# A change to a kernel

A Trainium2 kernel in Tile for eight cores. Each change is traced through the code before it is run; then its result is given, and at the end why.

## The inputs

From the reference program:

~~~python
D_MODEL = 1024
BATCH = 1
SEQ = 2048
DEPTH = 1
N_META = 16
GRID_W = 64
HEAD_DIM = 128
N_Q_HEADS = 4
N_KV_HEADS = 2
Q_GROUP = N_Q_HEADS // N_KV_HEADS
ATTN_W = N_Q_HEADS * HEAD_DIM
KV_W = N_KV_HEADS * HEAD_DIM
N_FOURIER_GROUPS = 4
FOURIER_GROUP_W = 128
FOURIER_W = N_FOURIER_GROUPS * FOURIER_GROUP_W
MIX_W = ATTN_W + FOURIER_W
IN_PROJ_W = ATTN_W + 2 * KV_W + FOURIER_W
D_FF = 4 * D_MODEL
Q_BLOCK = 128
ROPE_THETA = 10000.0
ROPE_AXIS_DIM = HEAD_DIM // 2
RMS_EPS = 1e-6
kernel_name = 'hymba_axial_gqa_fnet_encoder_block'
_drawn_inputs = setup_float32
def setup_float32(seed: int = 0) -> dict:
    key = jax.random.key(0)
    ks = jax.random.split(key, 16)
    f32 = jnp.float32
    def gain(k, shape):
        return 1.0 + 0.02 * jax.random.normal(k, shape, f32)
    x = jax.random.normal(ks[0], (BATCH, SEQ, D_MODEL), f32)
    meta_tokens = jax.random.normal(ks[1], (N_META, D_MODEL), f32)
    g_mix = gain(ks[2], (DEPTH, D_MODEL))
    w_in = jax.random.normal(ks[3], (DEPTH, D_MODEL, IN_PROJ_W), f32) * D_MODEL ** -0.5
    g_q = gain(ks[4], (DEPTH, HEAD_DIM))
    g_k = gain(ks[5], (DEPTH, HEAD_DIM))
    w_fourier = jax.random.normal(ks[6], (DEPTH, N_FOURIER_GROUPS, FOURIER_GROUP_W, FOURIER_GROUP_W), f32) * FOURIER_GROUP_W ** -0.5
    g_attn_out = gain(ks[7], (DEPTH, ATTN_W))
    g_fourier_out = gain(ks[8], (DEPTH, FOURIER_W))
    w_out = jax.random.normal(ks[9], (DEPTH, MIX_W, D_MODEL), f32) * MIX_W ** -0.5
    g_mlp = gain(ks[10], (DEPTH, D_MODEL))
    w_up = jax.random.normal(ks[11], (DEPTH, D_MODEL, D_FF), f32) * D_MODEL ** -0.5
    w_down = jax.random.normal(ks[12], (DEPTH, D_FF, D_MODEL), f32) * D_FF ** -0.5
    g_final = gain(ks[13], (D_MODEL,))
    return {'x': x, 'meta_tokens': meta_tokens, 'g_mix': g_mix, 'w_in': w_in, 'g_q': g_q, 'g_k': g_k,
            'w_fourier': w_fourier, 'g_attn_out': g_attn_out, 'g_fourier_out': g_fourier_out, 'w_out': w_out,
            'g_mlp': g_mlp, 'w_up': w_up, 'w_down': w_down, 'g_final': g_final}
def setup_float32(seed=0):
    import zlib
    import numpy as np
    out = dict(_drawn_inputs(seed))
    spreads = {}
    factors = {'g_q': 5.227,
     'g_k': 4.577,
     'g_attn_out': 5.432,
     'g_fourier_out': 5.578,
     'g_mlp': 3.862,
     'g_final': 2.742}
    for name, (base, spread) in spreads.items():
        noise = np.random.default_rng([zlib.crc32(name.encode()), seed]).standard_normal(out[name].shape)
        drawn = base * np.exp(spread * noise) if base else spread * noise
        out[name] = __import__('jax').numpy.asarray(drawn.astype(out[name].dtype))
    for name, factor in factors.items():
        out[name] = (out[name] * factor).astype(out[name].dtype)
    return out
def setup_inputs():
    return {k: jnp.asarray(v).astype(jnp.bfloat16) for k, v in setup_float32(0).items()}
~~~

## The kernel

This version passes the check below.

~~~python
import math
import numpy as np
import concourse.bass as bass
from concourse import mybir
from concourse.replica_groups import CoreAddress, get_dma_mask_from_physical, logical_to_physical_core_id
BF = mybir.dt.bfloat16
F16 = mybir.dt.float16
F32 = mybir.dt.float32
AF = mybir.ActivationFunctionType
OP = mybir.AluOpType
AX = mybir.AxisListType
L = 2064
NM = 16
TOK = 256
EPS = 1e-6
KB = 1024
def input_shard_spec():
    return {
        "x": (None, ("core_a", "core_b", "hbm"), None),
        "w_fourier": (None, ("core_a", "core_b"), None, None),
    }
def _route(src, dst):
    s_, d_ = logical_to_physical_core_id(src), logical_to_physical_core_id(dst)
    a = CoreAddress.from_physical(d_)
    return (a.rid, a.pnc), get_dma_mask_from_physical(s_, d_)
def _rope_tables():
    inv = 10000.0 ** (-np.arange(0, 64, 2, dtype=np.float64) / 64)
    def tab(row, col):
        ar = inv[:, None] * row[None, :]
        ac = inv[:, None] * col[None, :]
        ang = np.concatenate([ar, ar, ac, ac], 0)
        return np.cos(ang), np.sin(ang)
    mc, ms = tab(np.full((NM,), -1.0), np.arange(NM, dtype=np.float64))
    real = np.zeros((8, 128, 2, TOK), np.float16)
    for c in range(8):
        t = np.arange(TOK) + c * TOK
        cc, ss = tab((t // 64).astype(np.float64), (t % 64).astype(np.float64))
        real[c, :, 0], real[c, :, 1] = cc, ss
    meta = np.stack([mc, ms], 1).astype(np.float16)
    return real, meta
def _dft_tables():
    main = np.zeros((2, 128, 2, 2, 4, 264))
    left = np.zeros((2, 5, 2, 2, 264))
    l = np.arange(517)
    wt = np.ones(517)
    wt[0] = wt[516] = 0.5
    for h in range(2):
        for par in range(2):
            k = 512 * h + 2 * np.arange(264) + par
            ang = 2 * np.pi * ((l[:, None] * k[None, :]) % L) / L
            for a, f in ((0, np.cos), (1, np.sin)):
                m = f(ang) * wt[:, None]
                main[h, :, a, par] = m[:512].reshape(4, 128, 264).transpose(1, 0, 2)
                left[h, :, a, par] = m[512:]
    return main.astype(np.float16).reshape(2, 128, 4224), left.astype(np.float16).reshape(2, 5, 1056)
def _small_consts():
    n = np.arange(128)
    ident = np.eye(128)
    R = np.zeros((128, 128))
    for d in range(128):
        if (d % 64) < 32:
            R[d + 32, d] = -1.0
        else:
            R[d - 32, d] = 1.0
    ang = 2 * np.pi * np.outer(n, n) / 128
    s = 1.0 / math.sqrt(128.0)
    return np.concatenate([ident, R, np.cos(ang) * s, np.sin(ang) * s], 1).astype(np.float16)
def kernel(tc, ins, outs):
    nc = tc.nc
    E = mybir.EngineType
    with tc.manual_schedule(engines={E.PE, E.SP, E.Pool}):
        _body(tc, nc, ins, outs)
def _body(tc, nc, ins, outs):
    real_tab, meta_tab = _rope_tables()
    d_rope = nc.inline_tensor(real_tab.reshape(8, 128, 2 * TOK), name="rope_real")
    cst_np = np.concatenate([_small_consts(), meta_tab.reshape(128, 32)], 1)
    d_cst = nc.inline_tensor(np.ascontiguousarray(cst_np), name="small_cst")
    dft_main, dft_left = _dft_tables()
    d_dft = nc.inline_tensor(dft_main, name="dft_main")
    d_dfl = nc.inline_tensor(dft_left, name="dft_left")
    def after(inst, dep):
        tc.add_manual_dep(
            inst.ins, dep.ins.name,
            mybir.DependencyInfo(mybir.DependencyClass.Sync, mybir.DependencyReason.DATA),
            reason="paced load")
    x_d = ins["x"][0]
    w_in = ins["w_in"][0].rearrange("(k p) c -> p k c", p=128)
    w_up = ins["w_up"][0].rearrange("(k p) f -> p k f", p=128)
    w_dn = ins["w_down"][0].rearrange("(c t p) d -> c p t d", p=128, t=4)
    w_o = ins["w_out"][0].rearrange("(k p) d -> p k d", p=128)
    out_d = outs[0][0].rearrange("(r b p) d -> b p r d", b=2, p=128)
    GR = [list(range(8))]
    SC = 1.0 / math.sqrt(128.0)
    with tc.sbuf_pool(name="main", bufs=1) as pool, \
            tc.psum_pool(name="ps", bufs=1) as psp, \
            nc.allow_low_precision(reason="fp16/bf16 operands with fp32 accumulation"):
        def T(off, shape, dt, name):
            return pool.tile(shape, dt, name=name, tag=name, offset=int(off))
        def P(bank, shape, dt, name, off=0):
            return psp.tile(shape, dt, name=name, tag=name, offset=int(bank * 2048 + off))
        wup = [T(i * 8 * KB, [128, 8, 512], BF, f"wup{i}") for i in range(8)]
        wkv = T(64 * KB, [128, 8, 512], BF, "wkv")
        wu = T(72 * KB, [128, 8, 512], BF, "wu")
        wq = T(80 * KB, [128, 8, 512], BF, "wq")
        dft = T(88 * KB, [128, 2, 2, 4, 264], F16, "dft")
        dfl = T(88 * KB + 8448, [5, 2, 2, 264], F16, "dfl")
        fe = T(99 * KB, [128, 1034], F16, "fe")
        fo = T(99 * KB + 2080, [128, 1034], F16, "fo")
        kva = [T(107 * KB + b * 8256, [128, 8, 516], F16, f"kva{b}") for b in range(2)]
        usend = T(123.5 * KB, [128, 8, 256], F16, "usend")
        um = T(127.5 * KB, [128, 16], F16, "um")
        B2 = 144 * KB
        ulr = T(B2, [128, 2048], F16, "ulr")
        tt = T(B2 + 4160, [128, 2, 2, 4, 128], F16, "tt")
        ttl = T(B2 + 8256, [5, 2, 2, 128], F16, "ttl")
        xT = T(B2 + 9280, [128, 8, 272], F16, "xT")
        B3 = 160 * KB
        xfq = [T(B3 + b * 4128, [128, 4, 257], F32, f"xf{b}") for b in range(2)]
        xb = T(B3 + 8256, [128, 2, 1024], BF, "xb")
        B3b = B3 + 8256 + 4096
        kvm = [T(B3b + b * 1056, [128, 516], F16, f"kvm{b}") for b in range(2)]
        QT = T(B3b + 2112, [128, 4, 256], F16, "QT")
        B4 = B3b + 2112 + 2048
        ysend = T(B4, [128, 8, 256], F16, "ysend")
        yall = T(B4 + 4 * KB, [128, 8, 256], F16, "yall")
        PT = [T(B4 + 8 * KB + i * 2 * KB, [128, 2, 512], BF, f"PT{i}") for i in range(4)]
        aT = T(B4 + 16 * KB, [128, 4, 256], F16, "aT")
        yT = T(B4 + 18 * KB, [128, 4, 256], F16, "yT")
        B5 = B4 + 20 * KB
        cst = T(B5, [128, 544], F16, "cst")
        tabs = T(B5 + 1088, [128, 2, 272], F16, "tabs")
        idb = T(B5 + 2176, [128, 128], BF, "idb")
        onb = T(B5 + 2432, [128, 128], BF, "onb")
        gst = T(B5 + 2688, [16, 128], BF, "gst")
        gT = T(B5 + 2944, [128, 26], F32, "gT")
        wf = T(B5 + 3072, [128, 128], BF, "wf")
        AB = T(B5 + 3328, [128, 2, 128], F16, "AB")
        gfin = T(B5 + 3840, [128, 1024], BF, "gfin")
        kmeta = T(B5 + 5888, [128, 2, 16], F16, "kmeta")
        gsq = T(B5 + 5952, [128, 2], BF, "gsq")
        sm = T(B5 + 5984, [128, 64], F32, "sm")
        vmeta = T(B5 + 6240, [16, 2, 130], F16, "vmeta")
        xm = T(B5 + 6784, [16, 1024], BF, "xm")
        oall = T(B5 + 8832, [128, 4, 2, 128], F16, "oall")
        ob_ = [oall[:, :, b, :] for b in range(2)]
        jk = T(123.5 * KB, [128, 512], BF, "jk")
        gst1 = T(B5 + 11008, [8, 128], BF, "gst1")
        gqk = T(B5 + 11264, [2, 128], BF, "gqk")
        flg = T(B5 + 10880, [128, 16], F32, "flg")
        flgb = T(B5 + 10944, [128, 1], BF, "flgb")
        flgi = T(B5 + 10976, [1, 1], mybir.dt.int32, "flgi")
        B6 = 128 * KB
        junk = T(B6 + 7 * KB + 512, [128, 1024], BF, "junk")
        hn = T(B6 + 2 * KB, [128, 2, 1024], F16, "hn")
        hnm = T(B6 + 6 * KB, [16, 1024], F16, "hnm")
        ident = cst[:, 0:128]
        Rm = cst[:, 128:256]
        Cc = cst[:, 256:384]
        Sc = cst[:, 384:512]
        xv = x_d.rearrange("(b p) d -> p b d", p=128)
        nc.sync.dma_start(out=xb[:, 0], in_=xv[:, 0])
        nc.scalar.dma_start(out=xb[:, 1], in_=xv[:, 1])
        nc.gpsimd.dma_start(out=xm[:], in_=ins["meta_tokens"][:, :])
        nc.sync.dma_start(out=gst1[0:8, :], in_=ins["g_mix"][0].rearrange("(k p) -> k p", p=128))
        nc.sync.dma_start(out=cst[:, 0:128], in_=d_cst[:, 0:128])
        nc.sync.dma_start(out=wkv[:, :, 0:256], in_=w_in[:, :, 512:768])
        nc.gpsimd.dma_start(out=gqk[0:1, :], in_=ins["g_q"][:, :])
        nc.gpsimd.dma_start(out=gqk[1:2, :], in_=ins["g_k"][:, :])
        nc.sync.dma_start(out=wkv[:, :, 256:512], in_=w_in[:, :, 768:1024])
        nc.sync.dma_start(out=cst[:, 128:544], in_=d_cst[:, 128:544])
        pid = nc.sync.partition_id()
        nc.sync.dma_start(out=tabs[:, :, 0:256], in_=d_rope[bass.ds(pid, 1), :, :].rearrange("o p (a t) -> p (o a) t", a=2))
        for q in range(2):
            nc.sync.dma_start(out=wq[:, 4 * q:4 * q + 4, :], in_=w_in[:, 4 * q:4 * q + 4, 0:512])
        nc.gpsimd.dma_start(out=gst[0:4, :], in_=ins["g_attn_out"][0].rearrange("(k p) -> k p", p=128))
        nc.gpsimd.dma_start(out=gst[4:8, :], in_=ins["g_fourier_out"][0].rearrange("(k p) -> k p", p=128))
        nc.gpsimd.dma_start(out=gst[8:16, :], in_=ins["g_mlp"][0].rearrange("(k p) -> k p", p=128))
        for q in range(2):
            nc.sync.dma_start(out=wu[:, 4 * q:4 * q + 4, :], in_=w_in[:, 4 * q:4 * q + 4, 1024:1536])
        nc.sync.dma_start(out=wf[:], in_=ins["w_fourier"][0, 0])
        pid_v = nc.vector.partition_id()
        pid_t = nc.tensor.partition_id()
        nc.vector.memset(sm[:], 0.0)
        epsT = sm[:, 63:64]
        nc.vector.memset(epsT, EPS)
        nc.scalar.activation(sm[:, 62:63], epsT, AF.Abs_reciprocal_sqrt, bias=epsT, scale=1.0)
        warm = T(B6, [128, 512], BF, "warm")
        nc.vector.memset(onb[:], 1.0)
        nc.vector.memset(warm[:], 0.0)
        pw = P(5, [128, 512], F32, "pw")
        for _ in range(7):
            nc.tensor.matmul(pw[:], onb[:], warm[:], start=True, stop=True)
        for b in range(2):
            nc.vector.memset(kvm[b][:, 256:516].rearrange("p (a f) -> p a f", f=130)[:, :, 128:130], 1.0)
        nc.vector.memset(vmeta[:, :, 128:130], 1.0)
        nc.vector.tensor_copy(out=idb[:], in_=ident)
        def rstd(dst, ss, n, p=128):
            nc.scalar.activation(dst, ss, AF.Abs_reciprocal_sqrt, bias=epsT[0:p], scale=1.0 / n)
        for b in range(2):
            nc.scalar.activation(junk[:], xb[:, b, :], AF.Square, accum_out=sm[:, b:b + 1])
            rstd(sm[:, 4 + b:5 + b], sm[:, b:b + 1], 1024)
            nc.vector.tensor_scalar(out=hn[:, b, :], in0=xb[:, b, :], scalar1=sm[:, 4 + b:5 + b], scalar2=None, op0=OP.mult)
        pg = P(7, [128, 8], BF, "pg")
        nc.tensor.transpose(pg[:], gst1[:], idb[0:8, 0:8])
        nc.vector.tensor_copy(out=gT[:, 0:8], in_=pg[:])
        g_mix, g_q, g_k = gT[:, 0:8], gT[:, 8:9], gT[:, 9:10]
        g_at, g_fo, g_ml = gT[:, 10:14], gT[:, 14:18], gT[:, 18:26]
        nc.scalar.activation(junk[0:16], xm[:], AF.Square, accum_out=sm[0:16, 2:3])
        rstd(sm[0:16, 6:7], sm[0:16, 2:3], 1024, 16)
        nc.vector.tensor_scalar(out=hnm[:], in0=xm[:], scalar1=sm[0:16, 6:7], scalar2=None, op0=OP.mult)
        for b in range(2):
            px = P(b, [128, 8, 128], F16, f"px{b}")
            for k in range(8):
                nc.tensor.transpose(px[:, k, :], hn[:, b, k * 128:(k + 1) * 128], ident)
            for q in range(2):
                ks = slice(4 * q, 4 * q + 4)
                nc.vector.tensor_tensor(out=xT[:, ks, b * 128:128 + b * 128], in0=px[:, ks, :],
                                        in1=g_mix[:, ks].unsqueeze(2).to_broadcast([128, 4, 128]), op=OP.mult)
        pxm = P(6, [128, 8, 16], F16, "pxm")
        def meta_transpose():
            for k in range(8):
                nc.tensor.transpose(pxm[:, k, :], hnm[:, k * 128:(k + 1) * 128], ident[0:16, 0:16])
            nc.vector.tensor_tensor(out=xT[:, :, 256:272], in0=pxm[:],
                                    in1=g_mix.unsqueeze(2).to_broadcast([128, 8, 16]), op=OP.mult)
        nshift = sm[:, 10:11]
        def shift_of_gains():
            pgq = P(7, [128, 2], BF, "pgq")
            nc.tensor.transpose(pgq[:], gqk[:], idb[0:2, 0:2])
            nc.vector.tensor_copy(out=gT[:, 8:10], in_=pgq[:])
            nc.vector.tensor_tensor(out=gsq[:], in0=gT[:, 8:10], in1=gT[:, 8:10], op=OP.mult)
        def shift_of_gains2():
            pgs = P(7, [128, 2], F32, "pgs")
            nc.tensor.matmul(pgs[:], onb[:], gsq[:], start=True, stop=True)
            nc.vector.memset(sm[:, 11:12], 0.5)
            nc.vector.tensor_copy(out=sm[:, 8:10], in_=pgs[:])
            nc.vector.tensor_scalar(out=nshift, in0=sm[:, 8:9], scalar1=sm[:, 9:10], scalar2=1.0 / (128.0 * 128.0), op0=OP.mult, op1=OP.mult)
            nc.gpsimd.tensor_tensor(out=nshift, in0=nshift, in1=sm[:, 11:12], op=OP.pow)
            nc.vector.tensor_scalar(out=nshift, in0=nshift, scalar1=-4.0, scalar2=None, op0=OP.mult)
        rhs_ = {}
        def st_(n):
            return 4 * n
        def rope_a(pp, n, g, idx, base):
            qg = T(base, [128, 2, n], F16, f"qg{idx}")
            sq = T(base + st_(n), [128, 2, n], BF, f"sq{idx}")
            nc.scalar.activation(sq[:], pp[:], AF.Square)
            nc.scalar.activation(qg[:], pp[:], AF.Copy, scale=g)
            return qg, sq, base
        def rope_b(st, n, tab, outs_, idx, pr, ps):
            qg, sq, base = st
            rh = T(base + 2 * st_(n), [128, 2, n], F16, f"rh{idx}")
            rhs_[idx] = rh
            t2 = T(base + 3 * st_(n), [128, 2, n], F16, f"t2{idx}")
            for j in range(2):
                nc.tensor.matmul(ps[:, j, :], onb[:], sq[:, j, :], start=True, stop=True)
            for j in range(2):
                nc.tensor.matmul(pr[:, j, :], Rm, qg[:, j, :], start=True, stop=True)
            nc.scalar.activation(rh[:], ps[:], AF.Abs_reciprocal_sqrt, bias=epsT, scale=1.0 / 128)
            cosb = tab[:, 0:1, :].to_broadcast([128, 2, n])
            sinb = tab[:, 1:2, :].to_broadcast([128, 2, n])
            nc.vector.tensor_tensor(out=t2[:], in0=pr[:], in1=sinb, op=OP.mult)
            nc.vector.tensor_tensor(out=qg[:], in0=qg[:], in1=cosb, op=OP.mult)
            nc.vector.tensor_tensor(out=qg[:], in0=qg[:], in1=t2[:], op=OP.add)
            for o_, sl in outs_:
                nc.vector.tensor_tensor(out=o_, in0=qg[:, :, sl], in1=rh[:, :, sl], op=OP.mult)
        ka = {}
        def kproj(b):
            n = 128 + 16 * b
            pk = P(2 + b, [128, 2, n], F32, f"pk{b}")
            for j in range(2):
                for k in range(8):
                    nc.tensor.matmul(pk[:, j, :], wkv[:, k, j * 128:(j + 1) * 128], xT[:, k, b * 128:b * 128 + n],
                                     start=(k == 0), stop=(k == 7))
            ka[b] = rope_a(pk, n, g_k, b, B6 + 10 * KB + b * 2 * KB)
        def vproj(b):
            pv = P(4 + b, [128, 256], F32, f"pv{b}")
            for k in range(8):
                nc.tensor.matmul(pv[:], xT[:, k, b * 128:128 + b * 128], wkv[:, k, 256:512],
                                 start=(k == 0), stop=(k == 7))
            nc.scalar.activation(kvm[b][:, 256:516].rearrange("p (a f) -> p a f", f=130)[:, :, 0:128], pv[:].rearrange("p (j d) -> p j d", j=2), AF.Copy)
        def krope(b):
            kb_ = kvm[b][:, 0:256].rearrange("p (j t) -> p j t", j=2)
            if b == 0:
                kp = P(6, [128, 2, 2, 128], F32, "kp0")
                rope_b(ka[0], 128, tabs[:, :, 0:128], [(kb_, slice(0, 128))], 0, kp[:, 0], kp[:, 1])
            else:
                pr = P(7, [128, 2, 144], F32, "kpr1")
                ps = P(2, [128, 2, 144], F32, "kps1")
                rope_b(ka[1], 144, tabs[:, :, 128:272], [(kb_, slice(0, 128)), (kmeta[:], slice(128, 144))], 1, pr, ps)
        pu = [P(2 + q, [128, 2, 256], F32, f"pu{q}") for q in range(2)]
        us = usend[:].rearrange("p (g h) t -> p g h t", h=2)
        def uproj(g):
            for k in range(8):
                nc.tensor.matmul(pu[g // 2][:, g % 2, :], wu[:, k, g * 128:(g + 1) * 128], xT[:, k, 0:256],
                                 start=(k == 0), stop=(k == 7))
        def u_out(q):
            gs = slice(2 * q, 2 * q + 2)
            nc.vector.tensor_copy(out=us[:, gs, 0, :], in_=pu[q][:])
            nc.vector.tensor_copy(out=us[:, gs, 1, :], in_=us[:, gs, 0, :])
        q_st = {}
        def qproj(q, between=None):
            pq = P(q, [128, 2, 256], F32, f"pq{q}")
            for j in range(2):
                h = 2 * q + j
                if j == 1 and between is not None:
                    between()
                for k in range(8):
                    nc.tensor.matmul(pq[:, j, :], wq[:, k, h * 128:(h + 1) * 128], xT[:, k, 0:256],
                                     start=(k == 0), stop=(k == 7))
            q_st[q] = rope_a(pq, 256, g_q, 2 + q, q * 4 * KB)
        def qrope(q):
            pr = P(4 + 2 * q, [128, 2, 256], F32, f"qpr{q}")
            ps = P(5 + 2 * q, [128, 2, 256], F32, f"qps{q}")
            rope_b(q_st[q], 256, tabs[:, :, 0:256], [(QT[:, 2 * q:2 * q + 2, :], slice(0, 256))], 2 + q, pr, ps)
        shift_of_gains()
        nc.vector.tensor_copy(out=tabs[:, :, 256:272], in_=cst[:, 512:544].rearrange("p (a t) -> p a t", a=2))
        kproj(0)
        meta_transpose()
        vproj(0)
        krope(0)
        kproj(1)
        shift_of_gains2()
        vproj(1)
        qproj(0, lambda: krope(1))
        qproj(1)
        pvm = P(3, [16, 256], F32, "pvm")
        for k in range(8):
            nc.tensor.matmul(pvm[:], xT[:, k, 256:272], wkv[:, k, 256:512], start=(k == 0), stop=(k == 7))
        nc.scalar.activation(vmeta[:, :, 0:128], pvm[:].rearrange("p (j d) -> p j d", j=2), AF.Copy)
        qrope(0)
        uproj(0)
        pg2 = P(7, [128, 16], BF, "pg2")
        nc.tensor.transpose(pg2[:], gst[:], idb[0:16, 0:16])
        nc.vector.tensor_copy(out=gT[:, 10:26], in_=pg2[:])
        uproj(1)
        u_out(0)
        qrope(1)
        pum = P(1, [128, 16], F32, "pum")
        for k in range(8):
            nc.tensor.matmul(pum[:], wu[:, k, bass.ds((pid_t // 2) * 128, 128)], xT[:, k, 256:272], start=(k == 0), stop=(k == 7))
        nc.scalar.activation(um[:], pum[:], AF.Copy)
        nc.scalar.activation(sm[:, 12:13], rhs_[3][:, 0, 0:1], AF.Exp)
        uproj(2)
        pab = P(0, [128, 2, 128], F32, "pab")
        nc.tensor.matmul(pab[:, 0, :], Cc, wf[:], start=True, stop=True)
        nc.tensor.matmul(pab[:, 1, :], Sc, wf[:], start=True, stop=True)
        nc.scalar.activation(AB[:], pab[:, 0:2, :], AF.Copy)
        uproj(3)
        u_out(1)
        with tc.collective(replica_groups=GR, shared_outs=[kva[0][:], kva[1][:], ulr[:]], sems=3) as cc:
            incs = [cc.remote_dma_broadcast_einops(kva[b][:], kvm[b][:], remote_sem=cc.sems[b], repeat="R p f -> S p R f")
                    for b in range(2)]
            incs.append(cc.remote_dma_broadcast_einops(ulr[:].rearrange("p (r t) -> p r t", r=8), usend[:],
                                                       remote_sem=cc.sems[2], rearrange="R p S f -> S p R f"))
            for s_, i_, t_ in zip(cc.sems, incs, (kva[0], kva[1], ulr)):
                cc.wait_inc(s_, i_, acquire=[t_[:]])
        fd = T(80 * KB, [128, 2, 2, 520], F16, "fd")
        def folds():
            for dst, op in ((fe, OP.add), (fo, OP.subtract)):
                nc.vector.tensor_tensor(out=dst[:, 16:1033], in0=ulr[:, 0:1017], in1=ulr[:, 1016:2033][:, ::-1], op=op)
                nc.vector.tensor_tensor(out=dst[:, 1:16], in0=um[:, 1:16], in1=ulr[:, 2033:2048][:, ::-1], op=op)
                nc.vector.tensor_tensor(out=dst[:, 0:1], in0=um[:, 0:1], in1=um[:, 0:1], op=op)
            for a, src in ((0, fe), (1, fo)):
                for par in range(2):
                    op = OP.add if (a + par) % 2 == 0 else OP.subtract
                    nc.vector.tensor_tensor(out=fd[:, a, par, 0:517], in0=src[:, 0:517], in1=src[:, 516:1033][:, ::-1], op=op)
        def f_ttl():
            ptl = P(6, [5, 2, 2, 128], F32, "ptl")
            for a in range(2):
                for par in range(2):
                    nc.tensor.matmul(ptl[:, a, par, :], fd[:, a, par, 512:517], AB[:, a, :], start=True, stop=True)
            nc.vector.tensor_copy(out=ttl[:], in_=ptl[:])
        def f_tt(a, par):
            pt_ = P(7 - par, [128, 4, 128], F32, f"pT{a}{par}")
            for lt in range(4):
                nc.tensor.matmul(pt_[:, lt, :], fd[:, a, par, lt * 128:(lt + 1) * 128], AB[:, a, :], start=True, stop=True)
            nc.vector.tensor_copy(out=tt[:, a, par], in_=pt_[:])
        ls = 1.0 / math.sqrt(float(L))
        P_ = T(72 * KB, [128, 2, 264], F32, "Psb")
        D_ = T(75 * KB, [128, 528], F16, "Dsb")
        M_ = T(77 * KB, [128, 528], F16, "Msb")
        yf = ysend[:].rearrange("p s t -> p (s t)")
        def f_pq(par, a):
            pp = P(6 + a, [128, 264], F32, f"pPQ{a}{par}")
            for lt in range(4):
                nc.tensor.matmul(pp[:], tt[:, a, par, lt, :], dft[:, a, par, lt, :], start=(lt == 0), stop=False)
            nc.tensor.matmul(pp[:], ttl[:, a, par, :], dfl[:, a, par, :], start=False, stop=True)
            if a == 0:
                nc.vector.tensor_scalar(out=P_[:, par, :], in0=pp[:], scalar1=ls, scalar2=None, op0=OP.mult)
            else:
                for dst, sg in ((D_, -ls), (M_, ls)):
                    nc.vector.scalar_tensor_tensor(out=dst[:].rearrange("p (i r) -> p r i", r=2)[:, par, :], in0=pp[:], scalar=sg,
                                                   in1=P_[:, par, :], op0=OP.mult, op1=OP.add)
        def f_send():
            nc.vector.tensor_copy(out=yf[:, 0:512], in_=D_[:, 16:528])
            nc.vector.tensor_copy(out=yf[:, 512:1024], in_=D_[:, 16:528])
            nc.vector.tensor_copy(out=yf[:, 1024:1536], in_=M_[:, 1:513][:, ::-1])
            nc.vector.tensor_copy(out=yf[:, 1536:2048], in_=yf[:, 1024:1536])
            with tc.collective(replica_groups=GR, shared_outs=[yall[:]], sems=1) as cc:
                (recv,) = cc.sems
                inc = cc.remote_dma_broadcast_einops(yall[:], ysend[:], remote_sem=recv, rearrange="R p S f -> S p R f")
                cc.wait_inc(recv, inc, acquire=[yall[:]])
        def k_tile(t, j):
            if t == 16:
                return kmeta[:, j, :]
            return kva[t // 8][:, t % 8, j * 128:(j + 1) * 128]
        def v_tile(t, j, n=129):
            if t == 16:
                return vmeta[:, j, 0:n]
            return kva[t // 8][:, t % 8, 256 + j * 130:256 + j * 130 + n]
        groups = [(2 * i, 2 * i + 1) for i in range(8)] + [(16,)]
        marks = {}
        accs = [None, None]
        def scores(b, gi):
            ps = P(6 if 9 * b + gi == 1 else 0 if 9 * b + gi == 0 else 2 * ((9 * b + gi + 1) % 2), [128, 2, 512], F32, f"s{b}_{gi}")
            pt = PT[(9 * b + gi) % 4]
            m = 16 if groups[gi][0] == 16 else 128
            for i, t in enumerate(groups[gi]):
                for j in range(2):
                    mm = nc.tensor.matmul(ps[0:m, i, j * 256:(j + 1) * 256].rearrange("p (h q) -> p h q", h=2),
                                          k_tile(t, j), QT[:, 2 * j:2 * j + 2, b * 128:(b + 1) * 128],
                                          start=True, stop=True)
            marks[(b, gi)] = mm
            n = len(groups[gi])
            nc.scalar.activation(pt[0:m, 0:n, :], ps[0:m, 0:n, :], AF.Exp, bias=nshift[0:m], scale=SC)
        def pvmm(b, gi):
            if gi == 0:
                accs[b] = P(4, [128, 4, 256], F32, f"acc{b}")
            pt = PT[(9 * b + gi) % 4]
            m = 16 if groups[gi][0] == 16 else 128
            for i, t in enumerate(groups[gi]):
                for h in range(4):
                    nc.tensor.matmul(accs[b][:, h, 0:129], pt[0:m, i, h * 128:(h + 1) * 128], v_tile(t, h // 2),
                                     start=(t == 0 and h % 2 == 0), stop=(t == 16), skip_group_check=True)
        def normalize(b):
            acc = accs[b]
            lsum = sm[:, 16 + 4 * b:20 + 4 * b]
            nc.vector.tensor_copy(out=lsum.unsqueeze(2), in_=acc[:, :, 128:129])
            if b == 1:
                okl = flg[:, 0:8]
                nc.vector.tensor_scalar(out=okl, in0=sm[:, 16:24], scalar1=1e-22, scalar2=None, op0=OP.is_ge)
                nc.vector.tensor_scalar(out=flg[:, 8:16], in0=sm[:, 16:24], scalar1=1e30, scalar2=None, op0=OP.is_le)
                nc.vector.tensor_tensor(out=okl, in0=okl, in1=flg[:, 8:16], op=OP.mult)
                nc.vector.tensor_reduce(out=flgb[:], in_=okl, axis=AX.X, op=OP.min)
            rl = sm[:, 24 + 4 * b:28 + 4 * b]
            nc.vector.reciprocal(out=rl, in_=lsum)
            nc.vector.tensor_tensor(out=ob_[b], in0=acc[:, :, 0:128],
                                    in1=rl.unsqueeze(2).to_broadcast([128, 4, 128]), op=OP.mult)
        def attn_post(b, bank, tag=""):
            nc.scalar.activation(jk[:].rearrange("p (h d) -> p h d", h=4), ob_[b], AF.Square, accum_out=sm[:, 32 + b:33 + b])
            pt_ = P(bank, [128, 4, 128], F16, f"pat{tag}{b}")
            for h in range(4):
                nc.tensor.transpose(pt_[:, h, :], ob_[b][:, h, :], ident)
            nc.vector.tensor_tensor(out=aT[:, :, b * 128:(b + 1) * 128], in0=pt_[:],
                                    in1=g_at.unsqueeze(2).to_broadcast([128, 4, 128]), op=OP.mult)
        wo = T(128 * KB, [128, 8, 1024], BF, "wo")
        pieces = []
        def bulk(dst, src):
            ld = nc.sync.dma_start(out=dst, in_=src)
            after(ld, pieces[-3] if len(pieces) >= 3 else marks[(0, 2)])
            pieces.append(ld)
        fill = {(0, 5): [f_ttl], (0, 6): [lambda: f_tt(0, 0)], (0, 7): [lambda: f_tt(0, 1)], (0, 8): [lambda: f_tt(1, 0)]}
        scores(0, 0)
        folds()
        scores(0, 1)
        for gi in range(2, 9):
            pvmm(0, gi - 2)
            scores(0, gi)
            for f in fill.get((0, gi), []):
                f()
        dft_src = d_dft[bass.ds(pid % 2, 1), :, :].rearrange("o p (a r t k) -> p (o a) r t k", a=2, r=2, t=4)
        for a in range(2):
            bulk(dft[:, a], dft_src[:, a])
        bulk(dfl[:], d_dfl[bass.ds(pid % 2, 1), :, :].rearrange("o p (a r k) -> p (o a) r k", a=2, r=2))
        for q in (2, 3, 0, 1):
            bulk(wo[:, 2 * q:2 * q + 2, :], w_o[:, 2 * q:2 * q + 2, :])
        for i in range(8):
            for q in range(2):
                bulk(wup[i][:, 4 * q:4 * q + 4, :], w_up[:, 4 * q:4 * q + 4, i * 512:(i + 1) * 512])
        nc.sync.dma_start(out=gfin[:], in_=ins["g_final"][:].unsqueeze(0).to_broadcast([128, 1024]))
        pvmm(0, 7)
        f_tt(1, 1)
        scores(1, 0)
        f_pq(0, 0)
        pvmm(0, 8)
        normalize(0)
        f_pq(0, 1)
        scores(1, 1)
        f_pq(1, 0)
        pvmm(1, 0)
        f_pq(1, 1)
        f_send()
        scores(1, 2)
        pvmm(1, 1)
        scores(1, 3)
        pvmm(1, 2)
        scores(1, 4)
        pvmm(1, 3)
        attn_post(0, 6)
        scores(1, 5)
        pvmm(1, 4)
        scores(1, 6)
        pvmm(1, 5)
        scores(1, 7)
        hsel = (pid_v + 2) // 4 % 2
        ysel = T(B4, [128, 4, 256], F16, "ysel")
        ysq = T(B4 + 2 * KB, [128, 4, 256], BF, "ysq")
        nc.vector.tensor_copy(out=ysel[:].unsqueeze(2),
                              in_=yall[:].rearrange("p (g h) t -> p g h t", h=2)[:, :, bass.ds(hsel, 1), :])
        nc.vector.tensor_tensor(out=ysq[:], in0=ysel[:], in1=ysel[:], op=OP.mult)
        nc.vector.tensor_tensor(out=yT[:], in0=ysel[:], in1=g_fo.unsqueeze(2).to_broadcast([128, 4, 256]), op=OP.mult)
        def half_proj(dst, src, k0, b, hf):
            for k in range(4):
                nc.tensor.matmul(dst, src[:, k, b * 128:(b + 1) * 128], wo[:, k0 + k, hf * 512:(hf + 1) * 512],
                                 start=(k == 0), stop=(k == 3))
        pfs = {}
        def fpart(b, hf):
            if hf == 0:
                pfs[b] = P(2 - 2 * b, [128, 2, 512], F32, f"pf{b}")
            half_proj(pfs[b][:, hf, :], yT, 4, b, hf)
        def fadd(b):
            if True:
                nc.vector.scalar_tensor_tensor(out=xfq[b][:, :, 0:256], in0=pfs[b][:].rearrange("p a (i c) -> p (a i) c", i=2), scalar=rf[:, b:b + 1],
                                               in1=xb[:, b, :].rearrange("p (q c) -> p q c", q=4), op0=OP.mult, op1=OP.add)
        pvmm(1, 6)
        scores(1, 8)
        pssf = P(7, [128, 2, 1], F32, "pssf")
        for b in range(2):
            for g in range(4):
                nc.tensor.matmul(pssf[:, b, :], ysq[:, g, b * 128:(b + 1) * 128], onb[:, 0:1], start=(g == 0), stop=(g == 3))
        rf = sm[:, 36:38]
        nc.vector.memset(sm[:, 60:62], -0.5)
        nc.vector.tensor_scalar(out=rf, in0=pssf[:].rearrange("p b o -> p (b o)"), scalar1=1.0 / 512, scalar2=EPS, op0=OP.mult, op1=OP.add)
        nc.gpsimd.tensor_tensor(out=rf, in0=rf, in1=sm[:, 60:62], op=OP.pow)
        pvmm(1, 7)
        fpart(0, 0)
        pvmm(1, 8)
        normalize(1)
        fpart(0, 1)
        fadd(0)
        fpart(1, 0)
        pfl = P(7, [1, 1], F32, "pfl")
        nc.tensor.matmul(pfl[:], flgb[:], onb[:, 0:1], start=True, stop=True)
        nc.vector.tensor_copy(out=flgi[:], in_=pfl[:])
        attn_post(1, 6)
        fpart(1, 1)
        flag = nc.values_load(flgi[0:1, 0:1], min_val=0, max_val=128)
        def redo_with_max():
            pf_ = T(80 * KB, [128, 2064], BF, "fb_p")
            ptf = T(84.5 * KB, [128, 17, 128], BF, "fb_pt")
            qv = QT[:].rearrange("p h t -> p (h t)")
            ov = oall[:].rearrange("p h b d -> p (h b d)")
            with tc.For_i(0, 8) as i:
                j = i // 4
                sA = P(4, [128, 2048], F32, "fb_s")
                sav = P(2, [128, 160], F32, "fb_m")
                sB, av = sav[:, 0:16], sav[:, 16:145]
                q_ = qv[:, bass.ds(i * 128, 128)]
                for t in range(16):
                    nc.tensor.matmul(sA[:, t * 128:(t + 1) * 128], q_, kva[t // 8][:, t % 8, bass.ds(j * 128, 128)],
                                     start=True, stop=True)
                nc.tensor.matmul(sB, q_, kmeta[:].rearrange("p j t -> p (j t)")[:, bass.ds(j * 16, 16)], start=True, stop=True)
                nc.vector.tensor_reduce(out=sm[:, 50:51], in_=sA[:], axis=AX.X, op=OP.max)
                nc.vector.tensor_reduce(out=sm[:, 51:52], in_=sB, axis=AX.X, op=OP.max)
                nc.vector.tensor_tensor(out=sm[:, 52:53], in0=sm[:, 50:51], in1=sm[:, 51:52], op=OP.max)
                nc.vector.tensor_scalar(out=sm[:, 53:54], in0=sm[:, 52:53], scalar1=-SC, scalar2=None, op0=OP.mult)
                nc.scalar.activation(pf_[:, 0:2048], sA[:], AF.Exp, bias=sm[:, 53:54], scale=SC)
                nc.scalar.activation(pf_[:, 2048:2064], sB, AF.Exp, bias=sm[:, 53:54], scale=SC)
                for c in range(3):
                    n = 8 if c < 2 else 1
                    m = 128 if c < 2 else 16
                    pt_ = P(3, [128, 8, 128], BF, f"fb_t{c}")
                    for u in range(n):
                        t = 8 * c + u
                        nc.tensor.transpose(pt_[0:m, u, :], pf_[:, t * 128:t * 128 + m], idb[:])
                    nc.vector.tensor_copy(out=ptf[0:m, 8 * c:8 * c + n, :], in_=pt_[0:m, 0:n, :])
                for t in range(17):
                    if t == 16:
                        v_ = vmeta[:].rearrange("p j f -> p (j f)")[:, bass.ds(j * 130, 129)]
                    else:
                        v_ = kva[t // 8][:, t % 8, bass.ds(j * 130 + 256, 129)]
                    nc.tensor.matmul(av, ptf[0:(16 if t == 16 else 128), t, :], v_, start=(t == 0), stop=(t == 16))
                nc.vector.reciprocal(out=sm[:, 54:55], in_=av[:, 128:129])
                nc.vector.tensor_scalar(out=ov[:, bass.ds(i * 128, 128)], in0=av[:, 0:128], scalar1=sm[:, 54:55], scalar2=None, op0=OP.mult)
            for b in range(2):
                attn_post(b, 3, "fb")
        with tc.If(flag < 128):
            redo_with_max()
        fadd(1)
        mT = T(B3b, [128, 8, 256], BF, "mT")
        hb = [T(B4 + 8 * KB + 2 * KB * b, [128, 1024], BF, f"hb{b}") for b in range(2)]
        jk3 = T(B4 + 12 * KB, [128, 1024], BF, "jk3")
        ra = sm[:, 38:40]
        rstd(ra, sm[:, 32:34], 512)
        def apart(b, hf):
            pa = P((6 + hf) if b == 0 else (4 + hf), [128, 512], F32, f"pa{b}{hf}")
            half_proj(pa[:], aT, 0, b, hf)
            xh = xfq[b][:, 2 * hf:2 * hf + 2, 0:256]
            nc.vector.scalar_tensor_tensor(out=xh, in0=pa[:].rearrange("p (i c) -> p i c", i=2), scalar=ra[:, b:b + 1],
                                           in1=xh, op0=OP.mult, op1=OP.add)
            nc.scalar.activation(hb[b][:, hf * 512:(hf + 1) * 512].rearrange("p (i c) -> p i c", i=2), xh, AF.Copy)
        def mtrans(b, hf):
            pm = P(2 - 2 * b + hf, [128, 4, 128], BF, f"pm{b}{hf}")
            for k in range(4):
                kk = hf * 4 + k
                nc.tensor.transpose(pm[:, k, :], hb[b][:, kk * 128:(kk + 1) * 128], idb[:])
            nc.vector.tensor_tensor(out=mT[:, hf * 4:hf * 4 + 4, b * 128:(b + 1) * 128], in0=pm[:],
                                    in1=g_ml[:, hf * 4:hf * 4 + 4].unsqueeze(2).to_broadcast([128, 4, 128]), op=OP.mult)
        hT = T(B2, [128, 32, 256], BF, "hT")
        ups = {}
        UB = [6, 4, 0, 2]
        def up(f4, bs):
            if f4 not in ups:
                ups[f4] = P(UB[f4 % 4], [128, 4, 256], F32, f"up{f4}")
            pu_ = ups[f4]
            c = slice(bs[0] * 128, (bs[-1] + 1) * 128)
            for i in range(4):
                for k in range(8):
                    nc.tensor.matmul(pu_[:, i, c], wup[f4][:, k, i * 128:(i + 1) * 128], mT[:, k, c],
                                     start=(k == 0), stop=(k == 7), skip_group_check=True)
        def act2(f4):
            rr = T(B4 + (f4 % 2) * 2 * KB, [128, 4, 256], BF, f"rr{f4}")
            nc.scalar.activation(rr[:], ups[f4][:], AF.Relu)
            nc.vector.tensor_tensor(out=hT[:, 4 * f4:4 * f4 + 4, :], in0=rr[:], in1=rr[:], op=OP.mult)
        apart(0, 0)
        apart(0, 1)
        apart(1, 0)
        mtrans(0, 0)
        mtrans(0, 1)
        apart(1, 1)
        def r2_of(b):
            ss = sm[:, 40 + b:41 + b]
            nc.scalar.activation(jk3[:].rearrange("p (q c) -> p q c", q=4), xfq[b][:, :, 0:256], AF.Square, accum_out=ss)
            nc.vector.tensor_scalar(out=ss, in0=ss, scalar1=1.0 / 1024, scalar2=EPS, op0=OP.mult, op1=OP.add)
            nc.vector.reciprocal(out=sm[:, 42 + b:43 + b], in_=ss)
            nc.vector.tensor_copy(out=xfq[b][:, :, 256:257], in_=sm[:, 42 + b:43 + b].unsqueeze(1).to_broadcast([128, 4, 1]))
        up(0, [0])
        mtrans(1, 0)
        mtrans(1, 1)
        up(1, [0])
        up(0, [1])
        act2(0)
        up(1, [1])
        act2(1)
        for b in range(2):
            r2_of(b)
        wdn = [T(64 * KB + i * 8 * KB, [128, 4, 1024], BF, f"wdn{i}") for i in range(8)]
        for i in range(8):
            for q in range(2):
                bulk(wdn[i][:, 2 * q:2 * q + 2, :], w_dn[i][:, 2 * q:2 * q + 2, :])
        CH = [(0, 1), (128, 2), (192, 4), (224, 4)]
        g_f = ins["g_final"]
        gfs, xs, msum, gall = {1: gfin}, [], {}, []
        mm_off = {2: 6 * KB, 4: 6 * KB + 512}
        for c in (2, 4):
            m_ = T(B4 + mm_off[c], [128, c, 128 // c], F32, f"msum{c}")
            if c == 2:
                a0, a1 = ident[:, 0:64], ident[:, 64:128]
            else:
                a0, a1 = msum[2][:, 0, 0:32], msum[2][:, 0, 32:64]
            n = 128 // c
            nc.vector.tensor_tensor(out=m_[:], in0=a0.unsqueeze(1).to_broadcast([128, c, n]),
                                    in1=a1.unsqueeze(1).to_broadcast([128, c, n]), op=OP.add)
            msum[c] = m_
            gfs[c] = T(B4 + (4 if c == 2 else 5) * KB, [128, 1024 // c], BF, f"gfs{c}")
            for q in range(c):
                w = 1024 // c
                nc.sync.dma_start(out=gfs[c][q * n:(q + 1) * n, :], in_=g_f[q * w:(q + 1) * w].unsqueeze(0).to_broadcast([n, w]))
        xs_off = [None, B3 + 8256, B3 + 8256 + 2080, B4 + 14 * KB]
        gall_off = [0, 16 * KB, 24 * KB, 28 * KB]
        for i, (t0, c) in enumerate(CH):
            n = 128 // c
            gall.append(T(gall_off[i], [128, 8, 1024 // c], BF, f"gall{i}"))
            if c == 1:
                xs.append(xfq[0])
                continue
            x_ = T(xs_off[i], [128, 4 // c, 257], F32, f"xs{i}")
            for q in range(c):
                nc.sync.dma_start(out=x_[q * n:(q + 1) * n], in_=xfq[1][t0 - 128:t0 - 128 + n, q * 4 // c:(q + 1) * 4 // c, :])
            xs.append(x_)
        for f4 in range(2, 8):
            up(f4, [0, 1])
            act2(f4)
        def down(i, hook=None):
            t0, c = CH[i]
            n, w, u = 128 // c, 1024 // c, 4 // c
            acc = sm[:, 44 + 4 * i:48 + 4 * i]
            x_ = xs[i]
            pieces_ = [(0, 2), (2, 4)] if c == 1 else [(0, u)]
            for j, (u0, u1) in enumerate(pieces_):
                po = P([6, 4, 0, 2][i] + j, [128, 256 * (u1 - u0)], F32, f"po{i}{j}")
                for f in range(32):
                    if f == 12 and j == 0 and hook is not None:
                        hook()
                    for q in range(c):
                        nc.tensor.matmul(po[q * n:(q + 1) * n, :], hT[:, f, t0:t0 + n],
                                         wdn[f // 4][:, f % 4, q * w + u0 * 256:q * w + u1 * 256],
                                         start=(f == 0), stop=(f == 31), skip_group_check=True)
                xv_ = x_[:, u0:u1, 0:256]
                nc.vector.scalar_tensor_tensor(out=xv_, in0=po[:].rearrange("p (u d) -> p u d", d=256), scalar=x_[:, 0, 256:257],
                                               in1=xv_, op0=OP.mult, op1=OP.add)
                nc.scalar.activation(jk3[:, 0:256 * (u1 - u0)].rearrange("p (u d) -> p u d", d=256), xv_, AF.Square,
                                     accum_out=acc[:, j:j + 1])
        OB_OFF = [0, 2 * KB, 3 * KB, 3 * KB + 512]
        def final(i):
            t0, c = CH[i]
            u = 4 // c
            acc = sm[:, 44 + 4 * i:48 + 4 * i]
            x_ = xs[i]
            ro = acc[:, 2:3]
            if c == 1:
                nc.vector.tensor_tensor(out=ro, in0=acc[:, 0:1], in1=acc[:, 1:2], op=OP.add)
                rstd(ro, ro, 1024)
            else:
                pss = P([6, 4, 0, 2][i] + 1, [128, 1], F32, f"pss{i}")
                nc.tensor.matmul(pss[:], msum[c][:].rearrange("p c n -> p (c n)"), acc[:, 0:1], start=True, stop=True)
                rstd(ro, pss[:], 1024)
            o_ = T(B4 + 8 * KB + OB_OFF[i], [128, u, 256], BF, f"ob{i}")[:]
            nc.vector.scalar_tensor_tensor(out=o_, in0=x_[:, :, 0:256], scalar=ro,
                                           in1=gfs[c][:].rearrange("p (u d) -> p u d", d=256), op0=OP.mult, op1=OP.mult)
            return o_.rearrange("p u d -> p (u d)")
        ov_ = outs[0][0].rearrange("(r n) d -> n r d", r=8)
        def store(i, own=None):
            t0, c = CH[i]
            n, w = 128 // c, 1024 // c
            dst = outs[0][0].rearrange("(r n) (q w) -> q n r w", r=8, q=c)[:, t0:t0 + n]
            if own is not None:
                last_own[0] = nc.sync.dma_start(out=dst[:, :, 0, :], in_=own)
            else:
                for q in range(c):
                    on_act = q % 2 and i == 3
                    d_ = (nc.scalar if on_act else nc.sync).dma_start(out=dst[q, :, 1:8, :], in_=gall[i][q * n:(q + 1) * n, 1:8])
                    if on_act:
                        tc.add_manual_dep(d_.ins, last_own[0].ins.name,
                                          mybir.DependencyInfo(mybir.DependencyClass.NoSync, mybir.DependencyReason.DATA),
                                          reason="store order")
        last_own = [None]
        obs = {}
        down(0)
        for i in range(1, 4):
            down(i, lambda: obs.update({i - 1: final(i - 1)}))
        obs[3] = final(3)
        with tc.collective(replica_groups=GR, shared_outs=[g_[:] for g_ in gall], sems=4) as cc:
            for arm in tc.SwitchCoreId([mybir.EngineType.Pool, mybir.EngineType.SP, mybir.EngineType.Activation], n=128):
                r = arm.logical % 8
                if r == 0:
                    cc.wait_entry_barrier(synchronizes=[g_[:] for g_ in gall])
                    total = sum(_route(arm.logical + q, arm.logical)[1].bit_count() for q in range(1, 8))
                    for i in range(4):
                        store(i, obs[i])
                        cc.wait_inc(cc.sems[i], total, acquire=[gall[i][:]])
                        store(i)
                else:
                    (rid, pnc), mask = _route(arm.logical, arm.logical - r)
                    for i in range(4):
                        cc.remote_dma(gall[i][:, r, :], obs[i], remote_sem=cc.sems[i], pid=pnc, routing_id=rid, dma_engine_mask=mask)
~~~

## The check

Each version is built for the chip and then run in the instruction-level simulator with its race detector on. The run must end, and the outputs must be finite and agree with the reference within bounds. A version can fail by a data race, a semaphore race, a deadlock, NaN or inf, wrong values, a read of memory that it has not written, or a refusal by the build. The simulator fills memory that was never written with NaN and refuses most reads of bytes that still belong to an earlier tile. Tile gives a tile its slot at its first write; tiles of one tag take their slots in the order in which the code first writes them, while other ready work may be reordered; a deadlock over slots is found when the kernel is built.

## Change 1, to the kernel above

~~~diff
--- before.py
+++ after.py
@@ -288,8 +288,8 @@
                 rope_b(ka[1], 144, tabs[:, :, 128:272], [(kb_, slice(0, 128)), (kmeta[:], slice(128, 144))], 1, pr, ps)
         pu = [P(2 + q, [128, 2, 256], F32, f"pu{q}") for q in range(2)]
         us = usend[:].rearrange("p (g h) t -> p g h t", h=2)
-        def uproj(g):
-            for k in range(8):
+        def uproj(g, ks=range(8)):
+            for k in ks:
                 nc.tensor.matmul(pu[g // 2][:, g % 2, :], wu[:, k, g * 128:(g + 1) * 128], xT[:, k, 0:256],
                                  start=(k == 0), stop=(k == 7))
         def u_out(q):
@@ -332,27 +332,13 @@
         nc.tensor.transpose(pg2[:], gst[:], idb[0:16, 0:16])
         nc.vector.tensor_copy(out=gT[:, 10:26], in_=pg2[:])
         uproj(1)
+        qrope(1)
         u_out(0)
-        qrope(1)
         pum = P(1, [128, 16], F32, "pum")
         for k in range(8):
             nc.tensor.matmul(pum[:], wu[:, k, bass.ds((pid_t // 2) * 128, 128)], xT[:, k, 256:272], start=(k == 0), stop=(k == 7))
         nc.scalar.activation(um[:], pum[:], AF.Copy)
         nc.scalar.activation(sm[:, 12:13], rhs_[3][:, 0, 0:1], AF.Exp)
-        uproj(2)
-        pab = P(0, [128, 2, 128], F32, "pab")
-        nc.tensor.matmul(pab[:, 0, :], Cc, wf[:], start=True, stop=True)
-        nc.tensor.matmul(pab[:, 1, :], Sc, wf[:], start=True, stop=True)
-        nc.scalar.activation(AB[:], pab[:, 0:2, :], AF.Copy)
-        uproj(3)
-        u_out(1)
-        with tc.collective(replica_groups=GR, shared_outs=[kva[0][:], kva[1][:], ulr[:]], sems=3) as cc:
-            incs = [cc.remote_dma_broadcast_einops(kva[b][:], kvm[b][:], remote_sem=cc.sems[b], repeat="R p f -> S p R f")
-                    for b in range(2)]
-            incs.append(cc.remote_dma_broadcast_einops(ulr[:].rearrange("p (r t) -> p r t", r=8), usend[:],
-                                                       remote_sem=cc.sems[2], rearrange="R p S f -> S p R f"))
-            for s_, i_, t_ in zip(cc.sems, incs, (kva[0], kva[1], ulr)):
-                cc.wait_inc(s_, i_, acquire=[t_[:]])
         fd = T(80 * KB, [128, 2, 2, 520], F16, "fd")
         def folds():
             for dst, op in ((fe, OP.add), (fo, OP.subtract)):
@@ -459,9 +445,26 @@
             after(ld, pieces[-3] if len(pieces) >= 3 else marks[(0, 2)])
             pieces.append(ld)
         fill = {(0, 5): [f_ttl], (0, 6): [lambda: f_tt(0, 0)], (0, 7): [lambda: f_tt(0, 1)], (0, 8): [lambda: f_tt(1, 0)]}
+        with tc.collective(replica_groups=GR, shared_outs=[kva[0][:], kva[1][:]], sems=2) as cc:
+            incs = [cc.remote_dma_broadcast_einops(kva[b][:], kvm[b][:], remote_sem=cc.sems[b], repeat="R p f -> S p R f")
+                    for b in range(2)]
+            for s_, i_, t_ in zip(cc.sems, incs, kva):
+                cc.wait_inc(s_, i_, acquire=[t_[:]])
+        uproj(2)
+        pab = P(0, [128, 2, 128], F32, "pab")
+        nc.tensor.matmul(pab[:, 0, :], Cc, wf[:], start=True, stop=True)
+        nc.tensor.matmul(pab[:, 1, :], Sc, wf[:], start=True, stop=True)
+        nc.scalar.activation(AB[:], pab[:, 0:2, :], AF.Copy)
+        uproj(3, range(4))
         scores(0, 0)
+        uproj(3, range(4, 8))
+        u_out(1)
+        scores(0, 1)
+        with tc.collective(replica_groups=GR, shared_outs=[ulr[:]], sems=1) as cc:
+            inc = cc.remote_dma_broadcast_einops(ulr[:].rearrange("p (r t) -> p r t", r=8), usend[:],
+                                                 remote_sem=cc.sems[0], rearrange="R p S f -> S p R f")
+            cc.wait_inc(cc.sems[0], inc, acquire=[ulr[:]])
         folds()
-        scores(0, 1)
         for gi in range(2, 9):
             pvmm(0, gi - 2)
             scores(0, gi)
~~~

### Trace

1. The hunks in order.
 - `uproj(g, ks=range(8))`: the k loop becomes a parameter; touches `pu[g // 2]`, banks 2 and 3.
 - `qrope(1)` moves before `u_out(0)`: banks 6 and 7 (`qpr1`, `qps1`), `pu[0]` in bank 2, `usend`.
 - `uproj(2)`, `pab`, `AB`, `uproj(3)`, `u_out(1)` and the three-semaphore collective leave their place, which was before `fd` and `folds`.
 - After `fill`: a collective on `kva[0]`, `kva[1]` with `sems=2`; then `uproj(2)`, `pab` (bank 0), `AB`, `uproj(3, range(4))`, `scores(0, 0)` (banks 0 and 1), `uproj(3, range(4, 8))`, `u_out(1)`, `scores(0, 1)` (banks 6 and 7), a collective on `ulr` with `sems=1`, then `folds()`.

2. Does the split loop keep the accumulation flags? `start=(k == 0), stop=(k == 7)` tests the value of k. The first half has k = 0, 1, 2, 3, so start fires at 0 and stop never. The second has k = 4 to 7, stop at 7. Together there are eight matmuls into `pu[1][:, 1, :]` with one start and one stop. Calls without `ks` get 0 to 7. Operands are the same slices of `wu` and `xT`.

3. Does anything touch bank 3 while that group is open? `pu[1]` is `P(3, ...)`, 2 × 256 × 4 = 2048 bytes, exactly bank 3. Between the halves `scores(0, 0)` runs: 9·0 + 0 = 0 selects bank 0, and [2, 512] fp32 is 4096 bytes, banks 0 and 1. Its four matmuls each write 256 columns there with `start=True`. The Trainium skill's PSUM page limits a `first_mm` clear to the 2 KiB bank holding the output, so bank 3's bits survive and k = 4 adds to the partial sum. Within bank 3, the start of `uproj(3)` clears bits over the columns of `uproj(2)` too, but that group is finished, and clearing touches no data. Both halves of the bank are therefore right when `u_out(1)` reads.

4. Could the group check object to the pause? The call has no `skip_group_check`, and no open group without that flag is interleaved in the old text. The interleaved matmuls lie in another bank and each starts and stops itself, so no second group opens in the paused zero region. The checker's code is not printed. A check by zero region has nothing to report; a small residue of doubt remains.

5. Bank hand-over, trip by trip. Bank 0: `pq0` was read by `rope_a`; `pab` is written, read by the `AB` activation, then `s0_0` takes banks 0 and 1. Bank 1: `pq1`, then `pum`, read into `um`, both before `s0_0`. The tracker makes `scores(0, 0)` wait for both ACT reads, neither of which needs anything later. Bank 3: `pvm` is read into `vmeta` before `uproj(2)` writes. `s0_1` takes banks 6 and 7 after `qpr1` and `qps1` are read by `rope_b`. Next `scores(0, 2)`: 2·((2 + 1) % 2) = 2, banks 2 and 3, after `u_out(0)` and `u_out(1)` have both been issued in the text. `pvmm(0, 0)` opens `acc0` at bank 4, 4096 bytes, banks 4 and 5, last used by `qpr0`, `qps0`. Last trip gi = 8: 2·(9 % 2) = 2 again, unchanged. `ptl` in bank 6 at (0, 5) follows the exp of `s0_1`, far later.

6. The swap of `qrope(1)` and `u_out(0)`. `u_out` issues only VectorE copies, so TensorE's manual order is the same. `u_out(0)` reads `pu[0]` in bank 2, which `qrope(1)` does not use. `pg2` in bank 7 is copied to `gT` before `qps1` is written, as the text orders it. `rhs_[3]` is set inside `qrope(1)`, before its read by the `AF.Exp` on `sm[:, 12:13]`. Nothing loses its producer.

7. SBUF overlaps caused by the move. `fd` at 80 KB lies over `wq`, whose last reader is `qproj(1)`; its first write is in `folds()`. `P_`, `D_`, `M_` at 72, 75 and 77 KB lie over `wu`, which is now read later, by `uproj(3, range(4, 8))`. Their `T(...)` calls now precede that read, but the slots go at first write, for `P_` in `f_pq(0, 0)` and for `D_` and `M_` in `f_pq(0, 1)`, both after `scores(1, 0)`. So `wu` still owns its bytes when read. `wo` at 128 KB is also only named here. `ulr` is 144 to 148 KB; the K rope scratch ends at 140 KB + 2304 bytes, and `hn`, `hnm` end lower, so nothing old sits under it. `jk` over `usend` is first written in `attn_post(0, 6)`, after the send is traced.

8. Are the reads behind the waits? `scores(0, 0)` reads `kva[0][:, 0..1]` and `scores(0, 1)` reads `kva[0][:, 2..3]`; both follow `cc.wait_inc(s_, i_, acquire=[t_[:]])` with `zip(cc.sems, incs, kva)`: semaphore 0 with `kva[0]`, 1 with `kva[1]`. `folds()` reads `ulr` after `acquire=[ulr[:]]`, and `um` from its earlier activation. `usend` is wholly written before its send: `u_out(0)` fills g = 0, 1 and `u_out(1)` g = 2, 3, each for h = 0 and 1. `kvm[b]` is complete after `krope`, `vproj` and the ones memset, all earlier. `AB` is first read in `f_ttl`.

9. Can cores wait in a circle? Each core sends `kvm`, which depends only on its own x, weights and tables; then PE stops at `scores(0, 0)` until all eight K/V parts land. No K/V send waits on that PE point. After it, each PE finishes `uproj(3)`, VectorE fills `usend`, and the `ulr` send goes. Pool has its waits for `kva` before the second send in program order, and those are met by the first sends alone. The pow in `shift_of_gains2` is earlier on Pool. `folds` waits for all cores' `usend`, none of which needs `folds`. The chain is acyclic.

10. Semaphores. Three in one collective become two plus one, each paired with its own increment count returned by its own broadcast. No semaphore serves two sends inside a collective. How a collective's semaphores are recycled and how entry is ordered is in unprinted code; the printed waits close the first collective before the second is opened, and the second lists only `ulr` as shared. `f_send` later repeats the single-send form with `sems=1`.

11. Names and loop variables. `ks` inside `uproj` is a parameter and hides no needed outer value. `pu`, `us`, `wf` and `pab` keep their meaning between old and new place. `kva` is a list of two tiles, so the zip yields two trips. Shapes of both broadcasts are untouched. `marks[(0, 2)]` is still set before `bulk` uses it.

12. Weighing. No race, lost wait or wrong flag follows from the printed lines; the order of work changes but each producer stays ahead of its reader. The riskiest new access is the second half of `uproj(3)` accumulating in bank 3 after `scores(0, 0)`; the line `P(6 if ... else 0 if 9 * b + gi == 0 ...)` puts the scores in banks 0 and 1 and closes it. The remaining doubt is the unprinted collective and group checks. The forecast is a pass.

Verdict before the run: it passes the check (chance of passing: 85 in 100).

### Result

The version passed the check.

## Why change 1 passed

A near version read memory that it had not written, or went out of bounds:

~~~text
concourse.bass_interp.WorkerFailure: Worker process crashed during simulation: 1 (exit code 1), 2 (exit code 1), 3 (exit code 1), 4 (exit code 1), 5 (exit code 1), 6 (exit code 1), 7 (exit code 1), 8 (exit code 1)
Worker 1 raised RuntimeError: Attempt to read data for sbuf tensor kva0_117 (id: 21) accessed memory that's uninitialized
(The other workers' errors are in this exception's `raised`, and on stderr.)
~~~

From that version to this one:

~~~diff
--- before.py
+++ after.py
@@ -446,4 +446,9 @@
             pieces.append(ld)
         fill = {(0, 5): [f_ttl], (0, 6): [lambda: f_tt(0, 0)], (0, 7): [lambda: f_tt(0, 1)], (0, 8): [lambda: f_tt(1, 0)]}
+        with tc.collective(replica_groups=GR, shared_outs=[kva[0][:], kva[1][:]], sems=2) as cc:
+            incs = [cc.remote_dma_broadcast_einops(kva[b][:], kvm[b][:], remote_sem=cc.sems[b], repeat="R p f -> S p R f")
+                    for b in range(2)]
+            for s_, i_, t_ in zip(cc.sems, incs, kva):
+                cc.wait_inc(s_, i_, acquire=[t_[:]])
         uproj(2)
         pab = P(0, [128, 2, 128], F32, "pab")
@@ -456,11 +461,8 @@
         u_out(1)
         scores(0, 1)
-        with tc.collective(replica_groups=GR, shared_outs=[kva[0][:], kva[1][:], ulr[:]], sems=3) as cc:
-            incs = [cc.remote_dma_broadcast_einops(kva[b][:], kvm[b][:], remote_sem=cc.sems[b], repeat="R p f -> S p R f")
-                    for b in range(2)]
-            incs.append(cc.remote_dma_broadcast_einops(ulr[:].rearrange("p (r t) -> p r t", r=8), usend[:],
-                                                       remote_sem=cc.sems[2], rearrange="R p S f -> S p R f"))
-            for s_, i_, t_ in zip(cc.sems, incs, (kva[0], kva[1], ulr)):
-                cc.wait_inc(s_, i_, acquire=[t_[:]])
+        with tc.collective(replica_groups=GR, shared_outs=[ulr[:]], sems=1) as cc:
+            inc = cc.remote_dma_broadcast_einops(ulr[:].rearrange("p (r t) -> p r t", r=8), usend[:],
+                                                 remote_sem=cc.sems[0], rearrange="R p S f -> S p R f")
+            cc.wait_inc(cc.sems[0], inc, acquire=[ulr[:]])
         folds()
         for gi in range(2, 9):
~~~

The move could most easily have broken at the first read of the gathered K. `scores(0, 0)` reads `kva[0][:, 0]` and `kva[0][:, 1]` through `k_tile`, and `scores(0, 1)` reads slots 2 and 3. In this version the collective on `kva[0]` and `kva[1]` stands before `uproj(2)`, so `cc.wait_inc(s_, i_, acquire=[t_[:]])` is traced ahead of both reads.

By default `wait_inc` runs nothing itself; it makes this core's later accesses of the acquired buffers wait for the count. A read traced earlier gets no dependency.

The near version kept all three sends in one collective after `scores(0, 1)`. Its two scores calls therefore read `kva0` before any push was declared, and all eight workers crashed. Worker 1's message names `kva0_117` as uninitialized, which fits those lines; the message does not name the instruction, so `scores(0, 0)` is the likely reader.

`ulr` can be gathered later because its first reader, `folds()`, follows its own `acquire=[ulr[:]]`. The paused `pu[1]` group in bank 3 is safe as well: `scores(0, 0)` writes banks 0 and 1, and the PSUM page of the Trainium skill confines a `first_mm` clear to one bank.

On a chip. No chip run of this version is shown, and a pass in the simulator leaves that open.

The trace in hindsight. The forecast was right. Step 8 decided it: it matched each read of `kva` and `ulr` with an earlier `acquire`. Steps 3 and 5 recount correctly: 4096 bytes put the first scores in banks 0 and 1, and gi = 2 and gi = 8 both select bank 2. As to step 9's "Pool has its waits for `kva` before the second send in program order": without `block_collective=True`, `wait_inc` itself executes nothing on Pool. The absence of a cycle stands either way. The same goes for step 10's "the printed waits close the first collective before the second is opened": the printed `wait_inc` calls themselves execute nothing. Steps 4 and 10 left the group check and semaphore recycling to unprinted code; the pass settles both for the checker.

To carry over. When a gather and its first readers are reordered, check for each gathered buffer that its `wait_inc` with `acquire` is traced before the first read, since a read traced earlier does not wait for the count.
